# A change to a kernel

A Trainium2 kernel in raw Bass. Each change is traced through the code before it is run; then its result is given, and at the end why.

## The inputs

From the reference program:

~~~python
D_MODEL = 1024
BATCH = 1
SEQ = 256
DEPTH = 1
DEC_BATCH = 8
DEC_SEQ = 8
PAST_LEN = 2048
PAGE_SIZE = 128
GLA_HEADS = 4
GLA_DK = D_MODEL // 8
GLA_DV = D_MODEL // 4
GLA_KEY = GLA_HEADS * GLA_DK
GLA_VAL = GLA_HEADS * GLA_DV
GATE_RANK = 16
GATE_NORMALIZER = 16.0
GLA_CHUNK = 64
RMS_EPS = 1e-6
POOL_GROUPS = 4
POOL_WIDTH = D_MODEL // 2
POOL_GC = POOL_WIDTH // POOL_GROUPS
POOL_WINDOWS = (2, 4, 8, 16)
POOL_WMAX = 16
POOL_BUF = POOL_WMAX - 1
N_EXPERTS = 32
TOP_K = 4
D_FF = D_MODEL
SWIGLU_LIMIT = 7.0
GLU_ALPHA = 1.702
MOE_BLOCK = 128
LN_EPS = 1e-5
DEEPNORM_ALPHA = (2.0 * DEPTH) ** 0.25
DEEPNORM_BETA = (8.0 * DEPTH) ** -0.25
IN_SIZES = (GLA_KEY, GLA_KEY, GLA_VAL, GATE_RANK, GLA_VAL, POOL_WIDTH, D_MODEL, D_MODEL)
N_IN = sum(IN_SIZES)
kernel_name = 'gla_pool_gated_moe_deepnorm_step'
~~~

The reference program's inputs, by name, type and shape:

~~~text
x_prompt: float32 [1, 256, 1024]
x_sample: float32 [8, 8, 1024]
state_gla: float32 [1, 8, 4, 128, 256]
state_pool: float32 [1, 8, 15, 512]
w_in: float32 [1, 1024, 5648]
w_gk2: float32 [1, 16, 512]
b_gk: float32 [1, 512]
gla_norm_w: float32 [1, 256]
w_branch_gla: float32 [1, 1024, 1024]
w_pool_grp: float32 [1, 4, 128, 128]
pool_scale: float32 [1, 512]
w_branch_pool: float32 [1, 512, 1024]
b_gates: float32 [1, 2048]
w_out: float32 [1, 1024, 1024]
ln1_g: float32 [1, 1024]
ln1_b: float32 [1, 1024]
w_router: float32 [1, 1024, 32]
b_router: float32 [1, 32]
w_gu: float32 [1, 32, 1024, 2048]
b_gu: float32 [1, 32, 2048]
w_down: float32 [1, 32, 1024, 1024]
b_down: float32 [1, 32, 1024]
ln2_g: float32 [1, 1024]
ln2_b: float32 [1, 1024]
~~~

## The kernel

This version passes the check below. Parts that the changes do not touch are left out, as marked.

~~~python
from contextlib import ExitStack
import concourse.bass as bass
from concourse import mybir
D = 1024
KC = D // 128
NP, B, L = 256, 8, 8
NS = B * L
NT = NP + NS
HEADS, DK, DV = 4, 128, 256
C = 64
PBUF = 15
NE, TOPK = 32, 4
CAP = 64
PASSES = NT // CAP
RANKS = 24
# ... lines 16 to 18 left out
TILES = [(0, 128), (128, 128), (256, 64)]
ORDER = (2, 0, 1)
RING = 8
HIGH = 8
# ... lines 23 to 30 stand in the diff
             + [("bb", i) for i in range(2)]
             + [("out", i) for i in range(4)])
# ... lines 33 to 39 stand in the diff
            + [("gk", i) for i in range(4)] + [("q", i) for i in range(1, 4)]
            + [("v", j, t) for j in range(4) for t in range(3)]
# ... lines 42 to 63 left out
PERIOD = 4
CST = {}
# ... lines 66 to 75 left out
        at, n = CST[name]
# ... lines 77 to 95 left out
NID = NE * (PASSES - 1)
# ... lines 97 to 102 left out
BB = 7680
EE = 8960
GA2 = 9216
VR = 10240
KLT = 13312
OT = 14848
# ... lines 109 to 114 left out
CONST = 26624
BGU = CONST + NCST
COLS = BGU + 512
BR = COLS + 32
PACKED = BR + NE - CONST
# ... lines 120 to 149 stand in the diff
    f32 = mybir.dt.float32
    i32 = mybir.dt.int32
# ... lines 152 to 154 left out
    ds = bass.ds
    with ExitStack() as ctx:
        def sem(name):
            return ctx.enter_context(nc.semaphore(name))
        f32r = mybir.dt.float32r
        with nc.sbuf_tensor("under_x", [128, G], f32), nc.sbuf_tensor("x_alone", [128, KC * NT], f32) as x_alone:
            pass
        with nc.sbuf_tensor("arena_r", [128, ARENA], f32r) as ar_r, \
                nc.sbuf_tensor("ring_r", [128, MORE_AT, UNIT], f32r) as ring_r:
            pass
        ar = ctx.enter_context(nc.sbuf_tensor("arena", [128, ARENA], f32))
        ring = ctx.enter_context(nc.sbuf_tensor("ring", [128, MORE_AT, UNIT], f32))
        top_idx = ctx.enter_context(nc.sbuf_tensor("top_idx", [128, 8], u32))
        later = ctx.enter_context(nc.sbuf_tensor("later", [1, 2, RANKS], i32))
        n_later = ctx.enter_context(nc.sbuf_tensor("n_later", [1, 8], i32))
        ps = [ctx.enter_context(nc.psum_tensor(f"bank{i}", [128, 512], f32)) for i in range(8)]
        def reg(at, n, *dims, p=128, p0=0):
            v = ar[p0:p0 + p, at:at + n]
            if len(dims) == 1:
                v = v.rearrange("p (a b) -> p a b", a=dims[0])
            if len(dims) == 2:
                v = v.rearrange("p (a b c) -> p a b c", a=dims[0], b=dims[1])
            return v
        def cst(name, p=128, n=None):
            at, full = CST[name]
            return ar[0:p, CONST + at:CONST + at + (n or full)]
        ident = cst("ident")
        def reg_r(at, n, dim):
            return ar_r[:, at:at + n].rearrange("p (a b) -> p a b", a=dim)
# ... lines 184 to 192 left out
        bb = reg(BB, HEADS * NT, HEADS)
# ... lines 194 to 208 left out
        gb = reg(OT, 8 * NT, 8)
# ... lines 210 to 215 left out
        wrt = reg(WRT, 256, KC)
        pool_out_p = ar[0:PBUF, SP + 1024:SP + 1536]
# ... lines 218 to 248 stand in the diff
        oh = reg(RT, 3 * TOPK * NE, 3, TOPK)
        lists = ar[0:1, LISTS:LISTS + 2 * NID]
# ... lines 251 to 257 left out
        sm = reg(MISC + 30, 3 * TOPK, 3)
        rsum = reg(MISC + 42, 3)
# ... lines 260 to 266 stand in the diff
        cst_in = sem("cst_in")
        small_in = sem("small_in")
        bdn_in = sem("bdn_in")
# ... lines 270 to 314 left out
        h_ready = sem("h_ready")
# ... lines 316 to 320 left out
        soft4_done = sem("soft4_done")
        gwt_ready = sem("gwt_ready")
        lists_ready = sem("lists_ready")
        yb_full = sem("yb_full")
        yb_used = sem("yb_used")
# ... lines 326 to 329 left out
        dve_step = sem("dve_step")
# ... lines 331 to 337 stand in the diff
        slot_ready = sem("slot_ready")
        up_used = sem("up_used")
# ... lines 340 to 346 left out
        res_ready = sem("res_ready")
        pieces = sem("pieces")
        added = sem("added")
# ... lines 350 to 355 left out
        def bank(name):
            return ps[NO[name] % 8]
# ... lines 358 to 362 left out
        LAST = {}
# ... lines 364 to 382 left out
        def parts(n):
            chunks = 4 if MIX_UNITS[n][0] == "bb" else KC
            return [x.rearrange("p (c n) -> p c n", c=chunks)
                    for x in (ring[:, n % RING, :], ring_r[:, HIGH + n % 2, :], ring_r[:, n % RING, :])]
# ... lines 387 to 402 stand in the diff
            return filled[s], value if m is None else m * (16 * PERIOD * EXP_UNITS // SLOTS) + value
        def landed_later(pos, b):
            s = POSITIONS[pos]
            return filled[s], b * 16 + 16 * (MIX_FILLS[s] + NE * EXP_UNITS // SLOTS + 1)
# ... lines 407 to 410 left out
        ex = [ps[(i + EX0) % 8] for i in range(8)]
        block = ctx.enter_context(nc.Block())
        @block.sync
        def _(sp):
# ... lines 415 to 417 left out
            for n, (kind, i) in enumerate(MIX_UNITS):
                if n == 2:
                    sp.dma_start(wlr, w_lr.rearrange("p (c n) -> p c n", n=16)).then_inc(small_in, 16)
                    sp.dma_start(wgk2, w_gk2[0, :, :]).then_inc(small_in, 16)
                    sp.dma_start(ar[:, CONST:CONST + PACKED], c_cols).then_inc(cst_in, 16)
                if n >= RING:
                    sp.wait_ge(*full(LAST[MIX_UNITS[n - RING]]))
                sp.dma_start(ring[:, n % RING, :], w_mix[n, :, :]).then_inc(filled[n % RING], 16)
# ... lines 426 to 437 stand in the diff
                if m is not None:
                    count = m * (PERIOD * (UP_UNITS if was_up else DOWN_UNITS)) + count
                sp.wait_ge(up_used if was_up else down_used, count)
                is_up, e, j = unit_at(n)
                load_unit(is_up, e if m is None else m * PERIOD + e, j, n % SLOTS)
            sp.wait_ge(stored_s, 16 * HEADS)
            sp.wait_ge(stored_p, 16 * HEADS)
            sp.wait_ge(po_ready, 5)
# ... lines 446 to 452 stand in the diff
            for n in range(SLOTS, first):
# ... lines 454 to 460 left out
            sp.wait_ge(lists_ready, 1)
            count = sp.value_load(n_later[0:1, 0:1], min_val=0, max_val=RANKS)
            with sp.If(count > 0):
                with sp.Fori(0, count) as b:
# ... lines 465 to 471 stand in the diff
                else:
                    sp.wait_ge(ys_final, 2)
                dst = y_p[0, t0:t0 + n, :] if t < 2 else y_s.rearrange("b s d -> (b s) d")
                sp.dma_start(dst, y[0:n, t, :]).then_inc(y_stored, 16)
            sp.wait_ge(y_stored, 16 * 3)
            sp.wait_ge(stored_s, 16 * 4)
            sp.wait_ge(stored_p, 16 * 4)
        @block.gpsimd
        def _(pool):
# ... lines 481 to 508 left out
            for t, (t0, n) in enumerate(TILES):
                src = x_p[0, t0:t0 + n, :] if t < 2 else x_s.rearrange("b s d -> (b s) d")
                pool.dma_start(xr[0:n, t, :], src).then_inc(x_again, 16)
            pool.wait_ge(*full(("grp", 3)))
            pool.dma_start(ln1[0], ln1_g[0:1, :].broadcast_to([128, D])).then_inc(ln1_in, 16)
            pool.dma_start(ln1[1], ln1_b[0:1, :].broadcast_to([128, D])).then_inc(ln1_in, 16)
# ... lines 515 to 521 stand in the diff
            pool.wait_ge(ln2_in, 32)
            for t in range(2):
                pool.wait_ge(y_scaled, t + 1)
                for half in range(2):
                    part = y[:, t, half * 512:(half + 1) * 512]
# ... lines 527 to 529 left out
        def _(pe):
            mm = nc.tensor.matmul
# ... lines 532 to 539 left out
            def weights_times(kind, i, rhs, chunks=KC, per_unit=2, between=None):
# ... lines 541 to 544 left out
                f0 = (i % per_unit) * 128
# ... lines 546 to 707 left out
            def turn_h(t, h_count):
                n = TILES[t][1]
                for half in range(2):
                    pe.wait_ge(h_ready, h_count + half)
                    o = claim(("ht", t, half))
                    for c in range(4):
                        f0 = (4 * half + c) * 128
# ... lines 715 to 723 left out
            def ranks(t, mask_count):
# ... lines 725 to 731 left out
                mm(o[:, 0:NE], cst("upto", p=n), msk[0:n, t, :], start=not before, stop=True)\
                    .then_inc(full(("rk", t))[0], 1)
# ... lines 734 to 746 stand in the diff
            samples_times("out", 0, ga, counted=merged)
# ... lines 748 to 759 left out
            tokens_times("out", 3, 1, ga)
# ... lines 761 to 767 stand in the diff
            o = claim(("cnt",))
            for t, (t0, n) in enumerate(TILES):
                last = mm(o[0:1, 0:NE], cst("ones", p=n, n=1), msk[0:n, t, :], start=t == 0, stop=t == 2)
            last.then_inc(full(("cnt",))[0], 1)
            def gather(pair_count):
# ... lines 773 to 797 stand in the diff
                    nc.tensor.transpose(ex[2][:, c * 128:(c + 1) * 128], hg[:, c * 128:(c + 1) * 128], ident)
                pe.wait_ge(hu_ready, idx + 1)
# ... lines 800 to 882 stand in the diff
                with pe.Fori(0, count) as loop:
# ... lines 884 to 895 stand in the diff
            steps = [0]
            def link(ins):
                steps[0] += 1
                ins.then_inc(act_step, 1)
                act.wait_ge(act_step, steps[0])
            def high_part(n, half):
                act.wait_ge(filled[n % RING], 16 * (n // RING + 1))
# ... lines 903 to 1026 left out
            for i, t in enumerate(ORDER):
                n = TILES[t][1]
                act.wait_ge(var_ready, i + 1)
                A(rstd[0:n], mv[0:n, 1:2], ACT.Sqrt, bias=eps_ln[0:n]).then_inc(std_ready, 1)
                turned_h(t)
                act.wait_ge(ht_ready, 2 * i + 2)
# ... lines 1033 to 1043 stand in the diff
                A(hg, ex[0][:, :], ACT.Copy).then_inc(hg_ready, 1)
# ... lines 1045 to 1075 stand in the diff
                pair_of_blocks(act.snap(pair))
            pair_of_blocks(NE // 2 - 1, last=True)
            act.wait_ge(lists_ready, 1)
            count = act.value_load(n_later[0:1, 0:1], min_val=0, max_val=RANKS)
# ... lines 1080 to 1090 stand in the diff
                if t < 2:
                    act.wait_ge(y_centred, t + 1)
                    A(y[:, t, :], y[:, t, :], ACT.Copy, scale=rstd2[:, t:t + 1]).then_inc(y_scaled, 1)
        @block.vector
        def _(dve):
            V = nc.vector
            steps = [0]
            def link(ins):
                steps[0] += 1
                ins.then_inc(dve_step, 1)
                dve.wait_ge(dve_step, steps[0])
# ... lines 1102 to 1175 left out
            for h in range(HEADS):
# ... lines 1177 to 1201 left out
                for b in range(B):
                    name = ("kvs", h, b // 2)
                    ins = V.scalar_tensor_tensor(ss_st[h % 2][:, b, :], ss_st[h % 2][:, b, :], dec[:, h, 4 + b:5 + b],
# ... lines 1205 to 1284 left out
            for i in range(8):
                dve.wait_ge(*full(("bb", i)))
                ins = V.tensor_tensor(gb[:, i, :], gb[:, i, :], bank(("bb", i))[:, 0:NT], ALU.mult)
# ... lines 1288 to 1323 left out
            def first_onehot(t):
# ... lines 1325 to 1329 left out
                for e in range(2):
# ... lines 1331 to 1336 stand in the diff
                for side in range(2):
                    j = 2 * s + side
                    part = xr[0:NS, 2, j * 256:(j + 1) * 256]
# ... lines 1340 to 1342 left out
                dve.wait_ge(freed(("outs", s)), NO[("outs", s)] // 8 + 1)
# ... lines 1344 to 1349 stand in the diff
                    part = xr[:, t, j * 256:(j + 1) * 256]
                    V.scalar_tensor_tensor(part, part, ALPHA, bank(("out", j, t))[:, 0:256], ALU.mult, ALU.add)\
# ... lines 1352 to 1363 left out
                    elif j == 2:
# ... lines 1365 to 1382 stand in the diff
                V.tensor_copy(hu, ex[1][:, :]).then_inc(hu_ready, 1)
            def gated(idx, e, base, actt_read=None):
                dve.wait_ge(turned, idx + 1)
# ... lines 1386 to 1395 left out
                dve.wait_ge(gate_ready, idx + 1)
                V.scalar_tensor_tensor(u1[:, :, :], u1[:, :, :], 1.0, g1[:, :, :], ALU.add, ALU.mult).then_inc(blk, 1)
                dve.wait_ge(blk, base + 4)
                dve.wait_ge(swish_ready, idx + 1)
# ... lines 1400 to 1428 stand in the diff
            dve.wait_ge(soft4_ready, 3)
            for t, (t0, n) in enumerate(TILES):
# ... lines 1431 to 1441 left out
            link(last)
            for t, (t0, n) in enumerate(TILES):
# ... lines 1444 to 1450 stand in the diff
            link(V.tensor_tensor(found[:, 0:NID].rearrange("p (a e) -> p a e", e=NE), cnt4,
# ... lines 1452 to 1455 left out
            for r in range(RANKS // 8):
                src = found[:, (r % 2) * NID:(r % 2 + 1) * NID]
                dst = found[:, (1 - r % 2) * NID:(2 - r % 2) * NID]
# ... lines 1459 to 1461 left out
            link(V.tensor_copy(later[0:1, 0, :], top24))
            V.tensor_scalar(later[0:1, 1, :], later[0:1, 0, :], NE - 1, None, ALU.bitwise_and).then_inc(lists_ready, 1)
# ... lines 1464 to 1470 stand in the diff
            for t, (t0, n) in enumerate(TILES):
# ... lines 1472 to 1499 stand in the diff
                for half in range(2):
# ... lines 1501 to 1510 left out
def laid_out(given):
# ... lines 1512 to 1518 left out
    units = []
    for kind, i in MIX_UNITS:
        if kind in COL0:
            units.append(w_in[:, COL0[kind] + 256 * i:COL0[kind] + 256 * (i + 1)])
        elif kind == "bb":
            units.append(a["w_branch_pool"][0][:, 512 * i:512 * (i + 1)])
        else:
# ... lines 1526 to 1531 stand in the diff
    a["cols"] = np.concatenate([c_cols, bgu, vecs, np.zeros((128, 6), np.float32),
                                np.broadcast_to(a["b_router"][0], (128, NE))], axis=1)
# ... lines 1534 to 1551 left out
~~~

## The check

Each version is built for the chip and then run in the instruction-level simulator with its race detector on. The run must end, and the outputs must be finite and agree with the reference within bounds. A version can fail by a data race, a semaphore race, a deadlock, NaN or inf, wrong values, a read of memory that it has not written, or a refusal by the build. The simulator fills memory that was never written with NaN and refuses most reads of bytes that still belong to an earlier tile.

## Change 1, to the kernel above

~~~diff
--- before.py
+++ after.py
@@ -23,8 +23,9 @@
 XLOW = 10
 MORE = 4
 MORE_AT = 12
-SLOTS = MORE_AT + MORE
+SLOTS = (MORE_AT + MORE) // 2
 UNIT = 2048
+WIDE = 2 * UNIT
 MIX_UNITS = ([("k", i) for i in range(2)] + [("q", i) for i in range(2)] + [("v", i) for i in range(4)]
              + [(kind, i) for i in range(4) for kind in ("g", "ga")]
              + [("u", i) for i in range(2)] + [("ba", i) for i in range(4)] + [("gb", i) for i in range(4)]
@@ -33,7 +34,7 @@
 NSPLIT = len(MIX_UNITS) - 4
 UNIT_NO = {u: n for n, u in enumerate(MIX_UNITS)}
 NMIX = len(MIX_UNITS)
-UP_UNITS, DOWN_UNITS = KC, KC // 2
+UP_UNITS, DOWN_UNITS = KC // 2, KC // 4
 EXP_UNITS = UP_UNITS + DOWN_UNITS
 COL0 = {"q": 0, "k": 512, "v": 1024, "lr": 2048, "g": 2064, "u": 3088, "ga": 3600, "gb": 4624}
 PRODUCTS = ([("k", i) for i in range(4)] + [("lr",)] + [("q", 0)]
@@ -120,30 +121,35 @@
 DEC = BR + NE
 MISC = DEC + 48
 ARENA = MISC + 64
-H = 0
-Y = 3072
-XGT = 6144
-OHW = 7168
-ACTT = 7552
-G1 = 8064
-OH = 8704
-U1 = 9088
-SG = 9600
-HG = 10112
-HU = 10624
-RES = 11136
-RK = 12352
-GW = 12832
-MSK = 12928
-LG = 13024
-MX = 13120
-RT = 13152
-LISTS = 13536
-GWT = 14120
-BDR = 14440
-LN2 = BDR + D
-ST = LN2 + 2 * D
+Y = 0
+RK = 3072
+GW = 3552
+MSK = 3648
+LG = 3744
+RES = 3840
+MX = 4864
+RT = 4872
+LISTS = 5256
+XGT = 5816
+ACTT = 6840
+SLOT_T = 7352
+WS = 7672
+G1 = 7680
+U1 = 8192
+LOW1 = 8720
+SG = 9728
+HIGH_H = VR
+LOW2 = KLT
+OH = 14336
+IDR = 14720
+HG = 14848
+HU = 15360
+BDR = 15872
+GWT = 16896
+GWR = 17216
+LOW0 = 17408
 MORE_SLOTS = 18432
+LN2 = MORE_SLOTS
 def build(nc, x_p, x_s, state_gla, state_pool, w_gk2, w_grp,
           ln1_g, ln1_b, w_router, w_gu, w_down, b_down, ln2_g, ln2_b, x_t, w_mix, w_lr,
           c_cols, c_starts, c_lists, y_p, y_s, ngp, npp, ngs, nps):
@@ -218,31 +224,39 @@
         pool_out_s = ar[0:NS, SS:SS + 512]
         ln1 = (reg(KR, D), reg(BB, D))
         ln2 = (reg(LN2, D), reg(LN2 + D, D))
+        LN2_FREE = (NE - 1) * UP_UNITS + 1
+        LATER_AT = SLOTS - EXP_UNITS
         wlr = reg(KE, KC * 16, KC)
         wgk2 = ar[0:16, KE + 128:KE + 640]
         lrt = ar[0:16, KE + 640:KE + 960]
         x_raw = x_alone[:, :].rearrange("p (c t) -> p c t", c=KC)
-        bdn_rows = ar[0:NE, BDR:BDR + D]
-        gwt = ar[0:NE, GWT:GWT + NT]
+        bdn_rows = ar[0:3 * NE, BDR:BDR + D]
+        bdn_parts = ar_r[0:3 * NE, RES:RES + D]
+        gw3 = reg(SG, 9 * NE, 3, 3)
+        gwt = ar_r[0:3 * NE, GWT:GWT + NT]
         bgu = reg(BGU, 512, 16)
         cols = reg(COLS, 26)
         dec = reg(DEC, 48, HEADS)
         brt = reg(BR, NE)
-        hrow = reg(H, 3 * D, 3)
         y = reg(Y, 3 * D, 3)
+        hrow = y
+        h_parts = ([ar_r[:, HIGH_H + t * D:HIGH_H + (t + 1) * D] for t in range(3)],
+                   [ar_r[:, at:at + D] for at in (LOW0, LOW1, LOW2)])
         xgt = reg(XGT, 1024, KC)
-        onehot = reg(OH, 3 * 128, 3)
-        onehot_w = reg(OHW, 3 * 128, 3)
+        onehot = reg_r(OH, 3 * 128, 3)
+        ident_r = ar_r[:, IDR:IDR + 128]
         actt = reg(ACTT, 512, KC)
         g1 = reg(G1, 512, KC)
         u1 = reg(U1, 512, KC)
         sg = reg(SG, 512, KC)
         hg = reg(HG, 512)
         hu = reg(HU, 512)
-        res = reg(RES, D)
-        slot_t = reg(ST, NT)
+        res_parts = (ar_r[:, RES:RES + D], ar_r[:, BDR:BDR + D])
+        slot_t = ar_r[:, SLOT_T:SLOT_T + NT]
+        slot_w = reg(WS, 1)
         rank = reg(RK, 3 * PASSES * NE, 3)
         gw = reg(GW, 3 * NE, 3)
+        gw_parts = [reg_r(GWR + 96 * i, 3 * NE, 3) for i in range(2)]
         msk = reg(MSK, 3 * NE, 3)
         lg = reg(LG, 3 * NE, 3)
         mx = reg(MX, 8)
@@ -260,7 +274,7 @@
         rstd2 = reg(MISC + 45, 3)
         top24 = ar[0:1, LISTS + 4 * NID:LISTS + 4 * NID + RANKS]
         low = ar[0:1, LISTS + 4 * NID + RANKS:LISTS + 4 * NID + 2 * RANKS]
-        filled = [sem(f"slot{i}_filled") for i in range(SLOTS)]
+        filled = [sem(f"slot{i}_filled") for i in range(MORE_AT + MORE)]
         bank_full = [sem(f"bank{i}_full") for i in range(8)]
         bank_free = [sem(f"bank{i}_free") for i in range(8)]
         x_in = [sem(f"x_in{i}") for i in range(2)]
@@ -331,7 +345,13 @@
         act_step = sem("act_step")
         onehot_early = sem("onehot_early")
         onehot_ready = sem("onehot_ready")
-        onehot_w_ready = sem("onehot_w_ready")
+        parts_step = sem("parts_step")
+        parts_ready = sem("parts_ready")
+        ident_ready = sem("ident_ready")
+        bdn_high = sem("bdn_high")
+        bdn_ready = sem("bdn_ready")
+        gw_step = sem("gw_step")
+        res_high = sem("res_high")
         gathered = sem("gathered")
         xgt_ready = sem("xgt_ready")
         slots_turned = sem("slots_turned")
@@ -387,16 +407,15 @@
         def half_of(view, half):
             n = view.shape[2] // 2
             return view[:, :, half * n:(half + 1) * n]
-        POSITIONS = ([MORE_AT + i for i in range(MORE)] + [XLOW, XLOW + 1] + [(NMIX + i) % RING for i in range(4)]
-                     + [HIGH, HIGH + 1] + [(NMIX + i) % RING for i in range(4, 8)])
-        FREE_AFTER = ([None] * MORE + [("gb", 7)] * 2 + [LAST[u] for u in MIX_UNITS[-8:-4]] + [LAST[("bb", 1)]] * 2
-                      + [LAST[u] for u in MIX_UNITS[-4:]])
-        MIX_FILLS = [len(range(s, NMIX, RING)) if s < RING else 0 for s in range(SLOTS)]
+        POSITIONS = [MORE_AT, MORE_AT + 2, XLOW, 0, 2, HIGH, 4, 6]
+        FREE_AFTER = ([None] * (MORE // 2) + [("gb", 7)] + [LAST[MIX_UNITS[-7]], LAST[MIX_UNITS[-5]]] + [LAST[("bb", 1)]]
+                      + [LAST[MIX_UNITS[-3]], LAST[MIX_UNITS[-1]]])
+        MIX_FILLS = [len(range(s, NMIX, RING)) if s < RING else 0 for s in range(MORE_AT + MORE)]
         def slot_view(pos):
             s = POSITIONS[pos]
             if s < MORE_AT:
-                return ring[:, s, :]
-            return reg(MORE_SLOTS + (s - MORE_AT) * UNIT, UNIT)
+                return ring[:, s:s + 2, :].rearrange("p s n -> p (s n)")
+            return reg(MORE_SLOTS + (s - MORE_AT) * UNIT, WIDE)
         def landed(n, m=None):
             s = POSITIONS[n % SLOTS]
             value = 16 * (MIX_FILLS[s] + n // SLOTS + 1)
@@ -426,12 +445,8 @@
             def load_unit(is_up, e, j, pos):
                 s = POSITIONS[pos]
                 dst = slot_view(pos)
-                if is_up:
-                    src = w_gu[0, ds(e, 1), j * 128:(j + 1) * 128, :].rearrange("e p n -> p (e n)")
-                    sp.dma_start(dst, src).then_inc(filled[s], 16)
-                else:
-                    src = w_down[0, ds(e, 1), j * 256:(j + 1) * 256, :].rearrange("e (c p) n -> p (e c) n", p=128)
-                    sp.dma_start(dst.rearrange("p (c n) -> p c n", c=2), src).then_inc(filled[s], 16)
+                src = (w_gu if is_up else w_down)[ds(e, 1), j, :, :].rearrange("e p n -> p (e n)")
+                sp.dma_start(dst, src).then_inc(filled[s], 16)
             def next_unit(n, m=None):
                 was_up, e, j = unit_at(n - SLOTS)
                 count = e * (UP_UNITS if was_up else DOWN_UNITS) + j + 1
@@ -446,7 +461,7 @@
             sp.wait_ge(stored, 16 * 2)
             sp.wait_ge(late_in, 16 * (3 + B))
             for n in range(SLOTS):
-                if n >= MORE:
+                if n >= MORE // 2:
                     sp.wait_ge(*full(FREE_AFTER[n]))
                 load_unit(*unit_at(n), n)
             first = UNIT_SEQ[(True, 3, 0)]
@@ -465,7 +480,7 @@
                     e = sp.value_load(later[0:1, 1, ds(b, 1)], min_val=0, max_val=NE - 1)
                     sp.wait_ge(down_used, b * DOWN_UNITS + NE * DOWN_UNITS)
                     for j in range(EXP_UNITS):
-                        load_unit(j < UP_UNITS, e, j if j < UP_UNITS else j - UP_UNITS, j)
+                        load_unit(j < UP_UNITS, e, j if j < UP_UNITS else j - UP_UNITS, LATER_AT + j)
             for t, (t0, n) in enumerate(TILES):
                 if t < 2:
                     sp.wait_ge(y_final, 2 * t + 2)
@@ -515,7 +530,9 @@
             pool.wait_ge(*full(("bb", 7)))
             pool.dma_start(lists, c_lists).then_inc(late_in, 16)
             pool.wait_ge(*full(("lg", 1)))
-            pool.dma_start(bdn_rows, b_down[0, :, :]).then_inc(bdn_in, 16)
+            for i in range(3):
+                pool.dma_start(bdn_rows[i * NE:(i + 1) * NE, :], b_down[0, :, :]).then_inc(bdn_in, 16)
+            pool.wait_ge(up_used, LN2_FREE)
             pool.dma_start(ln2[0], ln2_g[0:1, :].broadcast_to([128, D])).then_inc(ln2_in, 16)
             pool.dma_start(ln2[1], ln2_b[0:1, :].broadcast_to([128, D])).then_inc(ln2_in, 16)
             pool.wait_ge(stored, 16 * 2)
@@ -734,13 +751,14 @@
             def released(i):
                 n = (i + EX0) % 8
                 pe.wait_ge(bank_free[n], LAST_USE[n])
-            def first_gather(tiles, first):
-                for c in range(KC):
+            def first_gather(tiles, half, first):
+                for c in range(4 * half, 4 * half + 4):
                     for t in tiles:
                         n = TILES[t][1]
-                        last = mm(ex[6 + c // 4][:, (c % 4) * 128:(c % 4 + 1) * 128], hrow[0:n, t, c * 128:(c + 1) * 128],
-                                  onehot[0:n, t, :], start=first and t == tiles[0] and c % 4 == 0, stop=not first,
-                                  skip_group_check=True)
+                        for a in range(2):
+                            last = mm(ex[6 + half][:, (c % 4) * 128:(c % 4 + 1) * 128], h_parts[a][t][0:n, c * 128:(c + 1) * 128],
+                                      onehot[0:n, t, :], start=first and t == tiles[0] and a == 0 and c % 4 == 0,
+                                      stop=not first and a == 1, skip_group_check=True)
                 return last
             for j in range(4):
                 pe.wait_ge(*unit_landed("out", j))
@@ -761,7 +779,9 @@
             released(6)
             released(7)
             pe.wait_ge(onehot_early, 1)
-            first_gather(ORDER[:2], True)
+            pe.wait_ge(parts_ready, 2)
+            for half in range(2):
+                first_gather(ORDER[:2], half, True)
             turn_h(1, 5)
             router(1, 6)
             ranks(1, 4)
@@ -773,25 +793,37 @@
                 pe.wait_ge(onehot_ready, pair_count)
                 for c in range(KC):
                     for t, (t0, n) in enumerate(TILES):
-                        last = mm(ex[6 + c // 4][:, (c % 4) * 128:(c % 4 + 1) * 128], hrow[0:n, t, c * 128:(c + 1) * 128],
-                                  onehot[0:n, t, :], start=t == 0, stop=t == 2)
-                last.then_inc(gathered, 1)
-            def turn_slots(pair_count):
-                pe.wait_ge(onehot_w_ready, pair_count)
+                        for a in range(2):
+                            last = mm(ex[6 + c // 4][:, (c % 4) * 128:(c % 4 + 1) * 128],
+                                      h_parts[a][t][0:n, c * 128:(c + 1) * 128], onehot[0:n, t, :],
+                                      start=t == 0 and a == 0, stop=t == 2 and a == 1)
+                    if c % 4 == 3:
+                        last.then_inc(gathered, 1)
+            def turn_slots():
                 for t, (t0, n) in enumerate(TILES):
-                    last = nc.tensor.transpose(ex[5][:, t0:t0 + n], onehot_w[0:n, t, :], ident[0:n, 0:n])
+                    mm(ex[5][:, t0:t0 + n], onehot[0:n, t, :], ident_r[0:n, 0:n], start=True, stop=True)
+                for t, (t0, n) in enumerate(TILES):
+                    for a in range(2):
+                        last = mm(ex[5][:, NT:NT + NE], onehot[0:n, t, :], gw_parts[a][0:n, t, :],
+                                  start=t == 0 and a == 0, stop=t == 2 and a == 1)
                 last.then_inc(slots_turned, 1)
-            def expert_up(where, half):
+            def expert_up(where, half, gathers=None, between=()):
                 for j in range(UP_UNITS):
+                    if gathers is not None and j % 2 == 0:
+                        pe.wait_ge(xgt_ready, 2 * gathers - 1 + j // 2)
                     pos, landing = where(j)
                     pe.wait_ge(*landing)
-                    w = slot_view(pos)
-                    for i in range(2):
-                        for side in range(2):
-                            last = mm(ex[i][side * CAP:(side + 1) * CAP, :], xgt[:, j, half * CAP:(half + 1) * CAP],
-                                      w[:, i * D + side * 512:i * D + (side + 1) * 512],
-                                      start=j == 0, stop=j == UP_UNITS - 1)
+                    w = slot_view(pos).rearrange("p (c n) -> p c n", c=2)
+                    for c in range(2):
+                        for i in range(2):
+                            for side in range(2):
+                                last = mm(ex[i][side * CAP:(side + 1) * CAP, :],
+                                          xgt[:, 2 * j + c, half * CAP:(half + 1) * CAP],
+                                          w[:, c, i * D + side * 512:i * D + (side + 1) * 512],
+                                          start=j == 0 and c == 0, stop=j == UP_UNITS - 1 and c == 1)
                     last.then_inc(up_used, 1)
+                    if j % 2 and between:
+                        between[j // 2]()
             def turn_up(idx):
                 pe.wait_ge(hg_ready, idx + 1)
                 for c in range(4):
@@ -800,83 +832,89 @@
                 for c in range(4):
                     last = nc.tensor.transpose(ex[3][:, c * 128:(c + 1) * 128], hu[:, c * 128:(c + 1) * 128], ident)
                 last.then_inc(turned, 1)
-            def expert_down(idx, where):
+            def expert_down(idx, where, between=None):
                 pe.wait_ge(act_ready, idx + 1)
                 for j in range(DOWN_UNITS):
                     pos, landing = where(j)
                     pe.wait_ge(*landing)
-                    w = slot_view(pos).rearrange("p (c n) -> p c n", c=2)
-                    for c in range(2):
+                    w = slot_view(pos).rearrange("p (c n) -> p c n", c=4)
+                    for c in range(4):
                         for side in range(2):
-                            last = mm(ex[4][side * CAP:(side + 1) * CAP, :], actt[:, 2 * j + c, :],
+                            last = mm(ex[4][side * CAP:(side + 1) * CAP, :], actt[:, 4 * j + c, :],
                                       w[:, c, side * 512:(side + 1) * 512], start=j == 0 and c == 0,
-                                      stop=j == DOWN_UNITS - 1 and c == 1)
+                                      stop=j == DOWN_UNITS - 1 and c == 3)
                     last.then_inc(down_used, 1)
+                    if j == 0 and between is not None:
+                        between()
             def units(is_up, e, m=None):
                 def where(j):
                     n = UNIT_SEQ[(is_up, e, j)]
                     return n % SLOTS, landed(n, m)
                 return where
-            def scatter(pair, blocks):
+            def scatter(pair, blocks, part):
                 pe.wait_ge(res_ready, blocks)
                 pe.wait_ge(slot_ready, pair + 1)
-                for i in range(6):
+                for i in range(3 * part, 3 * part + 3):
                     t, half = i // 2, i % 2
-                    t0, n = TILES[t]
+                    t0 = (0, 128, NT - 128)[t]
                     if i >= 3:
                         pe.wait_ge(added, pair * 6 + i - 2)
-                    mm(ex[5 + i % 3][0:n, :], slot_t[:, t0:t0 + n], res[:, half * 512:(half + 1) * 512],
-                       start=True, stop=True).then_inc(pieces, 1)
+                    for a in range(2):
+                        last = mm(ex[5 + i % 3][:, :], slot_t[:, t0:t0 + 128], res_parts[a][:, half * 512:(half + 1) * 512],
+                                  start=a == 0, stop=a == 1)
+                    last.then_inc(pieces, 1)
             def pair_of_blocks(p, m=None, first=False, last=False):
                 pair = p if m is None else m * 2 + p
                 e = 2 * p if m is None else m * 4 + 2 * p
                 turn_up(e)
-                if not first:
-                    scatter(pair - 1, e)
-                expert_up(units(True, 2 * p + 1, m), 1)
-                turn_slots(pair + 1)
+                expert_up(units(True, 2 * p + 1, m), 1,
+                          between=() if first else [lambda: scatter(pair - 1, e, 0), lambda: scatter(pair - 1, e, 1)])
                 if last:
                     pe.wait_ge(act_ready, e + 1)
                     turn_up(e + 1)
-                else:
+                if not first:
+                    pe.wait_ge(added, pair * 6 - 2)
+                expert_down(e, units(False, 2 * p, m), between=turn_slots)
+                if not last:
                     if not first:
                         pe.wait_ge(added, pair * 6)
                     gather(pair + 2)
-                expert_down(e, units(False, 2 * p, m))
-                if not last:
                     turn_up(e + 1)
-                if not last:
-                    pe.wait_ge(xgt_ready, pair + 2)
-                    expert_up(units(True, 2 * p + 2, m), 0)
+                    expert_up(units(True, 2 * p + 2, m), 0, gathers=pair + 2)
                 pe.wait_ge(res_ready, e + 1)
                 expert_down(e + 1, units(False, 2 * p + 1, m))
             pe.wait_ge(onehot_ready, 1)
-            first_gather(ORDER[2:], False).then_inc(gathered, 1)
+            pe.wait_ge(parts_ready, 3)
+            for half in range(2):
+                first_gather(ORDER[2:], half, False).then_inc(gathered, 1)
             released(0)
             released(1)
-            pe.wait_ge(xgt_ready, 1)
-            expert_up(units(True, 0), 0)
+            expert_up(units(True, 0), 0, gathers=1)
             pe.wait_ge(soft4_done, 1)
             o = claim(("gwt",))
             for t, (t0, n) in enumerate(TILES):
-                last = nc.tensor.transpose(o[0:NE, t0:t0 + n], gw[0:n, t, :], ident[0:n, 0:n])
+                last = nc.tensor.transpose(o[0:3 * NE, t0:t0 + n], gw3[0:n, t, :, :].rearrange("p a e -> p (a e)"), ident[0:n, 0:n])
             last.then_inc(full(("gwt",))[0], 1)
             for i in range(2, 6):
                 released(i)
             pe.wait_ge(gwt_ready, 1)
-            pe.wait_ge(bdn_in, 16)
-            for t, (t0, n) in enumerate(TILES):
+            pe.wait_ge(bdn_ready, 1)
+            for t in range(3):
+                t0 = (0, 128, NT - 128)[t]
                 for i in range(2):
-                    mm(ex[2 + 2 * t + i][0:n, :], gwt[:, t0:t0 + n], bdn_rows[:, i * 512:(i + 1) * 512],
+                    mm(ex[2 + 2 * t + i][:, :], gwt[:, t0:t0 + 128], bdn_parts[:, i * 512:(i + 1) * 512],
                        start=True, stop=True).then_inc(yb_full, 1)
             pe.wait_ge(yb_used, 6)
+            pe.wait_ge(ident_ready, 1)
+            pe.wait_ge(gw_step, 2)
             pair_of_blocks(0, first=True)
             with pe.Fori(0, NE // PERIOD - 1) as loop:
                 m = pe.snap(loop)
                 pair_of_blocks(1, m)
                 pair_of_blocks(2, m)
             pair_of_blocks(NE // 2 - 1, last=True)
-            scatter(NE // 2 - 1, NE)
+            scatter(NE // 2 - 1, NE, 0)
+            scatter(NE // 2 - 1, NE, 1)
             pe.wait_ge(lists_ready, 1)
             count = pe.value_load(n_later[0:1, 0:1], min_val=0, max_val=RANKS)
             with pe.If(count > 0):
@@ -884,12 +922,12 @@
                     b = pe.snap(loop)
                     pe.wait_ge(added, b * 6 + 6 * (NE // 2))
                     gather(b + NE // 2 + 1)
-                    turn_slots(b + NE // 2 + 1)
-                    pe.wait_ge(xgt_ready, b + NE // 2 + 1)
-                    expert_up(lambda j: (j, landed_later(j, b)), 0)
+                    turn_slots()
+                    expert_up(lambda j: (LATER_AT + j, landed_later(LATER_AT + j, b)), 0, gathers=b + NE // 2 + 1)
                     turn_up(b + NE)
-                    expert_down(b + NE, lambda j: (UP_UNITS + j, landed_later(UP_UNITS + j, b)))
-                    scatter(b + NE // 2, b + NE + 1)
+                    expert_down(b + NE, lambda j: (LATER_AT + UP_UNITS + j, landed_later(LATER_AT + UP_UNITS + j, b)))
+                    scatter(b + NE // 2, b + NE + 1, 0)
+                    scatter(b + NE // 2, b + NE + 1, 1)
         @block.scalar
         def _(act):
             A = nc.scalar.activation
@@ -1033,11 +1071,15 @@
                 for half in range(2):
                     act.sem_inc(freed(("ht", t, half)), 1)
             def keep_gathered(count):
-                act.wait_ge(gathered, count)
-                A(xgt[:, 0:4, :], ex[6][:, :].rearrange("p (c s) -> p c s", s=128), ACT.Copy)
-                A(xgt[:, 4:8, :], ex[7][:, :].rearrange("p (c s) -> p c s", s=128), ACT.Copy).then_inc(xgt_ready, 1)
-            def keep_slots(count):
+                for half in range(2):
+                    act.wait_ge(gathered, 2 * count - 1 + half)
+                    A(xgt[:, 4 * half:4 * half + 4, :], ex[6 + half][:, :].rearrange("p (c s) -> p c s", s=128), ACT.Copy)\
+                        .then_inc(xgt_ready, 1)
+            def keep_slots(count, experts):
                 act.wait_ge(slots_turned, count)
+                for half, e in enumerate(experts):
+                    p0 = half * CAP
+                    A(slot_w[p0:p0 + CAP, :], ex[5][p0:p0 + CAP, ds(NT + e, 1)], ACT.Copy)
                 A(slot_t, ex[5][:, 0:NT], ACT.Copy).then_inc(slot_ready, 1)
             def keep_gate(idx):
                 act.wait_ge(up_used, (idx + 1) * UP_UNITS)
@@ -1045,31 +1087,34 @@
             def swish(idx):
                 act.wait_ge(gate_ready, idx + 1)
                 A(sg[:, :, :], g1[:, :, :], ACT.Sigmoid, scale=GLU_ALPHA).then_inc(swish_ready, 1)
-            def keep_output(idx, half):
+            def keep_output(idx, half, count):
+                act.wait_ge(slot_ready, count)
                 act.wait_ge(down_used, (idx + 1) * DOWN_UNITS)
+                p0 = half * CAP
                 for side in range(2):
-                    last = A(res[half * CAP:(half + 1) * CAP, side * 512:(side + 1) * 512],
-                             ex[4][side * CAP:(side + 1) * CAP, :], ACT.Copy)
-                last.then_inc(res_ready, 1)
+                    last = A(res_parts[0][p0:p0 + CAP, side * 512:(side + 1) * 512],
+                             ex[4][side * CAP:(side + 1) * CAP, :], ACT.Copy, scale=slot_w[p0:p0 + CAP, 0:1])
+                last.then_inc(res_high, 1)
             def pair_of_blocks(pair, last=False):
                 e = pair * 2
                 swish(e)
                 keep_gate(e + 1)
-                keep_slots(pair + 1)
+                if last:
+                    swish(e + 1)
+                keep_slots(pair + 1, (e, e + 1))
+                keep_output(e, 0, pair + 1)
                 if not last:
                     keep_gathered(pair + 2)
-                if last:
-                    swish(e + 1)
-                keep_output(e, 0)
-                if not last:
                     swish(e + 1)
                     keep_gate(e + 2)
-                keep_output(e + 1, 1)
+                keep_output(e + 1, 1, pair + 1)
             for i, t in enumerate(ORDER):
                 n = TILES[t][1]
                 act.wait_ge(max_ready, i + 1)
                 A(sm[0:n, t, :], lg[0:n, t, 0:4], ACT.Exp).then_inc(soft4_ready, 1)
             keep_gathered(1)
+            act.wait_ge(bdn_in, 48)
+            A(bdn_parts, bdn_rows, ACT.Copy).then_inc(bdn_high, 1)
             keep_gate(0)
             pair_of_blocks(0)
             with act.Fori(1, NE // 2 - 1) as pair:
@@ -1080,11 +1125,12 @@
             with act.If(count > 0):
                 with act.Fori(0, count) as loop:
                     b = act.snap(loop)
+                    e = act.value_load(later[0:1, 1, ds(b, 1)], min_val=0, max_val=NE - 1)
                     keep_gathered(b + NE // 2 + 1)
-                    keep_slots(b + NE // 2 + 1)
+                    keep_slots(b + NE // 2 + 1, (e,))
                     keep_gate(b + NE)
                     swish(b + NE)
-                    keep_output(b + NE, 0)
+                    keep_output(b + NE, 0, b + NE // 2 + 1)
             for t, (t0, n) in enumerate(TILES):
                 act.wait_ge(var_ready, t + 4)
                 A(rstd2[0:n, t:t + 1], mv[0:n, 1:2], ACT.Sqrt, bias=eps_ln[0:n]).then_inc(std_ready, 1)
@@ -1331,6 +1377,14 @@
                     last = V.tensor_scalar(onehot[0:n, t, e * CAP:(e + 1) * CAP], cst("iota64", p=n),
                                            rank[0:n, t, e:e + 1], None, ALU.is_equal)
                 return last
+            def split_h(i, t):
+                n = TILES[t][1]
+                dve.wait_ge(h_ready, 2 * i + 2)
+                V.tensor_copy(h_parts[0][t][0:n, :], hrow[0:n, t, :]).then_inc(parts_step, 1)
+                dve.wait_ge(parts_step, i + 1)
+                V.tensor_tensor(h_parts[1][t][0:n, :], hrow[0:n, t, :], h_parts[0][t][0:n, :], ALU.subtract)\
+                    .then_inc(parts_ready, 1)
+            V.tensor_copy(ident_r, ident).then_inc(ident_ready, 1)
             dve.wait_ge(ln1_in, 32)
             for s in range(2):
                 dve.wait_ge(*full(("outs", s)))
@@ -1344,6 +1398,7 @@
                 stats(xr[0:NS, 2, :], NS, s)
             link(centred(xr[0:NS, 2, :], hrow[0:NS, 2, :], NS, 1, ln1[0], rstd[0:NS]))
             scaled(hrow[0:NS, 2, :], NS, rstd[0:NS], ln1[1], h_ready)
+            split_h(0, 2)
             for t in range(2):
                 for j in range(4):
                     dve.wait_ge(*full(("out", j, t)))
@@ -1365,18 +1420,15 @@
                         first_onehot(0).then_inc(onehot_early, 1)
                 link(centred(xr[:, t, :], hrow[:, t, :], 128, t + 2, ln1[0], rstd))
                 scaled(hrow[:, t, :], 128, rstd, ln1[1], h_ready)
-            dve.wait_ge(h_ready, 6)
+                split_h(t + 1, t)
             route(2, 1)
             first_onehot(1).then_inc(onehot_ready, 1)
-            def make_onehot(half, col):
+            def make_onehot(col, blocks=2):
                 for t, (t0, n) in enumerate(TILES):
-                    last = V.tensor_scalar(onehot[0:n, t, half * CAP:(half + 1) * CAP], cst("iota64", p=n),
-                                           rank[0:n, t, ds(col, 1)], None, ALU.is_equal)
-                return last
-            def make_onehot_w(half, col, e):
-                for t, (t0, n) in enumerate(TILES):
-                    last = V.tensor_scalar(onehot_w[0:n, t, half * CAP:(half + 1) * CAP], cst("iota64", p=n),
-                                           rank[0:n, t, ds(col, 1)], gw[0:n, t, ds(e, 1)], ALU.is_equal, ALU.mult)
+                    last = V.tensor_tensor(onehot[0:n, t, 0:blocks * CAP].rearrange("p (h s) -> p h s", h=blocks),
+                                           cst("iota64", p=n).unsqueeze(1).broadcast_to([n, blocks, CAP]),
+                                           rank[0:n, t, ds(col, blocks)].unsqueeze(2).broadcast_to([n, blocks, CAP]),
+                                           ALU.is_equal)
                 return last
             def keep_up(idx):
                 dve.wait_ge(up_used, (idx + 1) * UP_UNITS)
@@ -1400,29 +1452,40 @@
                 if actt_read is not None:
                     dve.wait_ge(down_used, actt_read)
                 V.tensor_tensor(actt[:, :, :], u1[:, :, :], sg[:, :, :], ALU.mult).then_inc(act_ready, 1)
-            def add_pieces(pair):
-                for i in range(6):
+            def add_pieces(pair, part):
+                for i in range(3 * part, 3 * part + 3):
                     t, half = i // 2, i % 2
                     n = TILES[t][1]
                     dve.wait_ge(pieces, pair * 6 + i + 1)
-                    part = y[0:n, t, half * 512:(half + 1) * 512]
-                    V.tensor_tensor(part, part, ex[5 + i % 3][0:n, :], ALU.add).then_inc(added, 1)
+                    piece = y[0:n, t, half * 512:(half + 1) * 512]
+                    V.tensor_tensor(piece, piece, ex[5 + i % 3][128 - n:, :], ALU.add).then_inc(added, 1)
+            def low_output(idx, half):
+                dve.wait_ge(res_high, idx + 1)
+                p0 = half * CAP
+                for side in range(2):
+                    f0 = side * 512
+                    last = V.scalar_tensor_tensor(res_parts[1][p0:p0 + CAP, f0:f0 + 512], ex[4][side * CAP:(side + 1) * CAP, :],
+                                                  slot_w[p0:p0 + CAP, 0:1], res_parts[0][p0:p0 + CAP, f0:f0 + 512],
+                                                  ALU.mult, ALU.subtract)
+                last.then_inc(res_ready, 1)
             def pair_of_blocks(pair, first=False, last=False):
                 e = pair * 2
                 gated(e, e, e * 4)
                 if not first:
-                    add_pieces(pair - 1)
-                    dve.wait_ge(slots_turned, pair)
-                make_onehot_w(0, e, e)
-                make_onehot_w(1, e + 1, e + 1).then_inc(onehot_w_ready, 1)
+                    add_pieces(pair - 1, 0)
+                keep_up(e + 1)
+                if not first:
+                    add_pieces(pair - 1, 1)
                 if not last:
-                    dve.wait_ge(gathered, pair + 1)
-                    make_onehot(0, e + 2)
-                    make_onehot(1, e + 3).then_inc(onehot_ready, 1)
-                keep_up(e + 1)
+                    dve.wait_ge(slots_turned, pair + 1)
+                    make_onehot(e + 2).then_inc(onehot_ready, 1)
+                    low_output(e, 0)
                 gated(e + 1, e + 1, e * 4 + 4, actt_read=(e + 1) * DOWN_UNITS if last else None)
-                if not last:
+                if last:
+                    low_output(e, 0)
+                else:
                     keep_up(e + 2)
+                low_output(e + 1, 1)
             for p in range(1, PASSES):
                 last = V.tensor_scalar(rank[:, :, p * NE:(p + 1) * NE], rank[:, :, 0:NE], -float(CAP * p), None, ALU.add)
             link(last)
@@ -1444,7 +1507,19 @@
                 last = V.tensor_reduce(gw[0:n, t, :], oh[0:n, t, :, :].rearrange("p i e -> p e i"),
                                        mybir.AxisListType.X, ALU.add)
             link(last)
-            dve.sem_inc(soft4_done, 1)
+            for t, (t0, n) in enumerate(TILES):
+                last = V.tensor_copy(gw3[0:n, t, :, :], gw[0:n, t, :].unsqueeze(1).broadcast_to([n, 3, NE]))
+            last.then_inc(soft4_done, 1)
+            for t, (t0, n) in enumerate(TILES):
+                last = V.tensor_copy(gw_parts[0][0:n, t, :], gw[0:n, t, :])
+            last.then_inc(gw_step, 1)
+            dve.wait_ge(gw_step, 1)
+            for t, (t0, n) in enumerate(TILES):
+                last = V.tensor_tensor(gw_parts[1][0:n, t, :], gw[0:n, t, :], gw_parts[0][0:n, t, :], ALU.subtract)
+            last.then_inc(gw_step, 1)
+            dve.wait_ge(bdn_high, 1)
+            V.tensor_tensor(bdn_parts[NE:2 * NE, :], bdn_rows[NE:2 * NE, :], bdn_parts[NE:2 * NE, :], ALU.subtract)\
+                .then_inc(bdn_ready, 1)
             dve.wait_ge(*full(("cnt",)))
             dve.wait_ge(late_in, 16 * (4 + B))
             cnt4 = bank(("cnt",))[0:1, 0:NE].unsqueeze(1).broadcast_to([1, PASSES - 1, NE])
@@ -1464,7 +1539,9 @@
             dve.wait_ge(lists_ready, 1)
             dve.sem_inc(freed(("cnt",)), 1)
             dve.wait_ge(*full(("gwt",)))
-            V.tensor_copy(gwt, bank(("gwt",))[0:NE, 0:NT]).then_inc(gwt_ready, 1)
+            link(V.tensor_copy(gwt, bank(("gwt",))[0:3 * NE, 0:NT]))
+            V.tensor_tensor(gwt[2 * NE:, :], bank(("gwt",))[2 * NE:3 * NE, 0:NT], gwt[2 * NE:, :], ALU.subtract)\
+                .then_inc(gwt_ready, 1)
             dve.wait_ge(gwt_ready, 1)
             dve.sem_inc(freed(("gwt",)), 1)
             keep_up(0)
@@ -1472,28 +1549,30 @@
                 for i in range(2):
                     dve.wait_ge(yb_full, 2 * t + i + 1)
                     V.scalar_tensor_tensor(y[0:n, t, i * 512:(i + 1) * 512], hrow[0:n, t, i * 512:(i + 1) * 512], ALPHA,
-                                           ex[2 + 2 * t + i][0:n, :], ALU.mult, ALU.add).then_inc(yb_used, 1)
+                                           ex[2 + 2 * t + i][128 - n:, :], ALU.mult, ALU.add).then_inc(yb_used, 1)
             pair_of_blocks(0, first=True)
             with dve.Fori(1, NE // 2 - 1) as pair:
                 pair_of_blocks(dve.snap(pair))
             pair_of_blocks(NE // 2 - 1, last=True)
-            add_pieces(NE // 2 - 1)
+            add_pieces(NE // 2 - 1, 0)
+            add_pieces(NE // 2 - 1, 1)
             count = dve.value_load(n_later[0:1, 0:1], min_val=0, max_val=RANKS)
             with dve.If(count > 0):
                 dve.wait_ge(slots_turned, NE // 2)
-                V.memset(onehot[:, :, CAP:], 0.0)
-                V.memset(onehot_w[:, :, CAP:], 0.0)
-                V.memset(res[CAP:, :], 0.0)
+                V.memset(onehot[:, :, CAP:].bitcast(f32), 0.0)
+                for part in res_parts:
+                    V.memset(part[CAP:, :].bitcast(f32), 0.0)
                 with dve.Fori(0, count) as loop:
                     b = dve.snap(loop)
                     col = dve.value_load(later[0:1, 0, ds(b, 1)], min_val=0, max_val=NE * PASSES - 1)
                     e = dve.value_load(later[0:1, 1, ds(b, 1)], min_val=0, max_val=NE - 1)
                     dve.wait_ge(slots_turned, b + NE // 2)
-                    make_onehot(0, col).then_inc(onehot_ready, 1)
-                    make_onehot_w(0, col, e).then_inc(onehot_w_ready, 1)
+                    make_onehot(col, 1).then_inc(onehot_ready, 1)
                     keep_up(b + NE)
                     gated(b + NE, e, b * 4 + NE * 4)
-                    add_pieces(b + NE // 2)
+                    low_output(b + NE, 0)
+                    add_pieces(b + NE // 2, 0)
+                    add_pieces(b + NE // 2, 1)
             dve.wait_ge(ln2_in, 32)
             dve.wait_ge(added, 6 * (NE // 2))
             for t, (t0, n) in enumerate(TILES):
@@ -1526,6 +1605,8 @@
             units.append((a["w_branch_gla"] if kind == "ba" else a["w_out"])[0][:, 256 * i:256 * (i + 1)])
     a["w_mix"] = np.stack([chunks(u) for u in units])
     a["w_lr"] = chunks(w_in[:, COL0["lr"]:COL0["lr"] + 16])
+    a["w_gu"] = a["w_gu"].reshape(NE, UP_UNITS, 2, 128, 2 * D).swapaxes(2, 3).reshape(NE, UP_UNITS, 128, WIDE)
+    a["w_down"] = a["w_down"].reshape(NE, DOWN_UNITS, 4, 128, D).swapaxes(2, 3).reshape(NE, DOWN_UNITS, 128, WIDE)
     c_cols, a["starts"], a["lists"] = constants()
     bgu = a["b_gu"][0].reshape(NE, 16, 128).transpose(2, 1, 0).reshape(128, 512)
     vecs = np.concatenate([a["b_gates"][0], a["b_gk"][0], a["gla_norm_w"][0], a["pool_scale"][0]]).reshape(26, 128).T
~~~

### Trace

1. Hunks in order.
- Constants: `SLOTS` 16→8, `WIDE` = 4096, up/down units 4 and 2; the arena map is rewritten.
- Views: `h_parts`, `gw3`, `gw_parts`, `bdn_parts`, `res_parts`, `slot_w`, float32r `onehot`, `gwt` and `slot_t`.
- Semaphores: `parts_ready`, `bdn_high`, `gw_step`, `res_high`, `ident_ready` and others.
- Ring: `POSITIONS`, `FREE_AFTER`, `LATER_AT`, `load_unit`.
- Pool: three `bdn_rows` loads; ln2 is moved behind `up_used`.
- PE: gathers in two parts, `turn_slots` with a weight product in bank ex[5], a split scatter, 128-row pieces.
- ACT: `keep_gathered` in halves, `slot_w`, scaled output, `bdn_high`.
- DVE: `split_h`, `low_output`, `gw3`, `gw_parts`, `add_pieces` in parts, offset `128 - n`.
- Host: weights repacked to wide rows.

2. Ring counts. There are 6 units per expert and 8 slots, so `PERIOD` = 4 experts give 24 units, or 3 fills per slot: 16*24//8 = 48 per trip. `FREE_AFTER` has 2+1+2+1+2 = 8 entries, and so has `POSITIONS`. Each view is 4096 wide: ring pairs 0-1, 2-3, 4-5, 6-7, 8-9 and 10-11, plus arena pairs at 18432 and 22528, ending at 26624 = `CONST`. This fits.

3. Later blocks use positions 2..7 (`LATER_AT` = 8-6). NE*6//8 = 24 earlier expert fills each, so `landed_later` waits for expert fill 25+b. Do those loads touch ln2? `LN2` = 18432 occupies position 0 only, which they never use. If the last eight units are U31 (4), D30 (2), D31 (2), position 0 last holds U31 j=0, released at `up_used` 125 = `LN2_FREE`. The `UNIT_SEQ` lines are left out, but the number agrees.

4. ex[5] is shared by `scatter` and `turn_slots`. Pair p's scatter of pair p-1 puts pieces i=0 and i=3 in ex[5]. i=3 is released at `added` = (p-1)*6+4 = 6p-2, exactly the wait `pe.wait_ge(added, pair * 6 - 2)`. The gather into ex[6], ex[7] waits for 6p. For p=1 these are 4 and 6. Closed.

5. `gathered` now counts two per pair. ACT waits for 2*count-1+half: 1 and 2 on the first, 3 and 4 on the second. PE waits `xgt_ready` for 2*gathers-1 before j=0 and 2*gathers before j=2; j=0 and 1 read chunks 0..3, j=2 and 3 read 4..7. They match.

6. `res_ready` moves to DVE. ACT scales ex[4] into the high part and raises `res_high`; DVE reads the same bank only after `res_high` idx+1, so the PSUM accesses are ordered. PE waits for `res_ready` e+1 before the next `expert_down`. In the last pair, ACT raises `swish_ready` before `keep_output`, and DVE's `gated` waits on `down_used`, which PE reaches without `res_ready` e+1. No cycle appears.

7. Short tile: `t0 = NT - 128` = 192, so the last 64 output rows are tokens 256..319, and `ex[...][128 - n:, :]` reads 64..127. For full tiles the offset is 0. The rows are right. `bdn_parts[NE:2 * NE]` starts at partition 32, the gwt tail at 64; both are quadrant starts.

8. Arena map, by start and length:
- Y 0–3072; RK +480 = 3552; GW, MSK, LG to 3840; RES to 4864; MX 4872; RT +384 = 5256.
- LISTS 4*128+48 = 560 to 5816; XGT to 6840; ACTT to 7352; SLOT_T to 7672; WS 7673.
- G1 7680–8192; U1 8192–8704.
- LOW1 8720 + 1024 = 9744. SG starts at 9728.
- HIGH_H 10240–13312; LOW2 13312–14336; OH to 14720; IDR to 14848; HG, HU to 15872; BDR to 16896; GWT to 17216; GWR +192 = 17408; LOW0 to 18432.

One pair overlaps: columns 9728..9743 are both `h_parts[1][1][:, 1008:1024]` and the first 16 columns of SG.

9. Are the lifetimes disjoint? `h_parts[1][1]` is the low part of tile 1. It is written by `split_h(2, 1)` and read by every gather through the last, so it must survive all pairs. SG carries `gw3` first, then `sg` for every expert. The lifetimes overlap completely.

10. First meeting. DVE raises `onehot_ready` after `first_onehot(1)`. PE then runs `first_gather(ORDER[2:], half, False)` with tile 1; for half=1, c=7, a=1 it reads columns 896..1023 of LOW1, bytes of 9728..9743 included. DVE goes on: rank offsets, `dve.wait_ge(soft4_ready, 3)`, links of its own, then `V.tensor_copy(gw3[0:n, t, :, :], ...)`. At t=0 this writes SG..SG+95.

11. Does something order the two? `soft4_ready` comes from ACT's Exp after `max_ready`, before ACT's `keep_gathered(1)`. DVE's links wait on its own steps. `gathered` is waited on by ACT only at this point, and DVE's first following wait on PE, `full(("cnt",))`, stands after the `gw3` copy and counts a product issued before this gather. Nothing holds the DVE write until PE has read. The skill's overview says that engines run in parallel and unsynchronised access to one memory is a hazard. The left-out lines between the soft4 wait and the copy are routing arithmetic in what is visible.

12. Should the order come out kindly, the damage remains: `sg` sigmoids lie where low residues of h belonged, so features 1008..1023 of tile 1's tokens are wrong in gathers from the second pair on. That is the value fault behind the race.

13. The fault met first is the unordered pair, PE reading LOW1's last 16 columns against DVE writing `gw3`. It should be reported as a data race before any output is compared; wrong values are the second candidate. The ring, bank and semaphore counts otherwise hold.

Verdict before the run: it fails with a data race (chance of passing: 4 in 100).

### Result

The version read memory that it had not written, or went out of bounds.

~~~text
RuntimeError: Attempt to read data for sbuf tensor arena_r (id: 8) accessed memory that's potentially conflicting with
  - arena (line 171, 
~~~

## Trying a fix

Step 8 found the overlap. `LOW1 = 8720` ends `h_parts[1][1]` at 9744, past `SG = 9728`. The gather's `arena_r` read meets 16 columns written through `arena` as `gw3` or `sg`; the cut message gives `arena` line 171. 8704, the end of `U1`, fits exactly.

~~~diff
--- before.py
+++ after.py
@@ -137,5 +137,5 @@
 G1 = 7680
 U1 = 8192
-LOW1 = 8720
+LOW1 = 8704
 SG = 9728
 HIGH_H = VR
~~~

`U1` covers 8192 to 8704 and `LOW1` now covers 8704 to 9728, where `SG` begins, so neither neighbour shares a column with it. No semaphore, count or arena total changes. The 16 columns gained on the left lie in the old `BB` span, whose printed uses end before `split_h` writes tile 1. The remaining risk is a second fault hidden behind this refused read, or a lifetime in a left-out line; both look small. Chance of passing: 93 in 100.

The patched version passed the check.

The patched version passed, which confirms that the shared columns 9728..9743 were the fault and that no second one stood behind them in this check; it was not run on a chip. The patch cures the fault: with `LOW1 = 8704` the region ends at 9728, where `SG` begins. It gives up nothing of the change and adds no wait.

## Why change 1 failed

The rule, taken from the message and the check, is that most reads under one tensor's name of bytes last written under another's are refused, even where the two names cover the same memory and the accesses are ordered. The read is met at the latest at `gather(2)` in pair 0: the `expert_down` before it waits for `act_ready`, which needs `swish(0)` to have written `sg`. Nothing printed settles whether the first gather met `gw3` earlier.

Before the change there were no low parts, and the gathers read `hrow` at 0..3071 through `ar`, far from `SG`. By the code a chip would be harmed (not run): weights or sigmoids would stand in for the low residues of features 1008..1023 in tile 1.

The trace in hindsight. Steps 8 and 9 found the overlap and the lifetimes. Step 13 is wrong: "It should be reported as a data race before any output is compared". It set a race against wrong values and never considered the name check, although `h_parts` lies in `ar_r` while `gw3` and `sg` lie in `ar`.

Step 12 followed the ordered case, saw foreign bytes in later gathers and called it a "value fault". A read under `arena_r` of bytes last written under `arena` stops the simulator before any values are compared. The damage that step 12 describes is what a chip would suffer. The gathers it names, from the second pair on, read after the write of `sg`, through `act_ready`, on every schedule, so a refusal was certain there if the run came that far. The first gather and the `gw3` copy of step 11 may come in either order.

The printed lines of `h_parts`, `reg` and `reg_r` showed this before the run. The race of step 11 rests on the same 16 columns, so the patched version does not have it.

To carry over. When an arena map is redrawn, add each start and length, and for every overlap note the tensor name of the last write and of the read. With two names over one arena, once bytes are overwritten under the other name, most reads of them under the first name stop the simulator unless the first name has written them again, before any comparison of values, however well the accesses are ordered.
